# A change to a kernel

A Trainium2 kernel in Tile. Each change is traced through the code before it is run; then its result is given, and at the end why.

## The inputs

From the reference program:

~~~python
D_MODEL = 1024
BATCH = 1
SEQ = 512
DEPTH = 1
MEM_LEN = 256
EPS = 1e-6
BRANCH_WIDTH = 512
N_BRANCH = 3
A_WIDTH = BRANCH_WIDTH
A_HEADS = 8
A_HEAD_DIM = A_WIDTH // A_HEADS
A_CONV = 4
RG_C = 8.0
B_HEADS = 4
B_DK = BRANCH_WIDTH // B_HEADS
B_DV = BRANCH_WIDTH // B_HEADS
B_CONV = 4
B_CHUNK = 64
C_WIDTH = BRANCH_WIDTH
C_GROUP = 16
C_GROUPS = C_WIDTH // C_GROUP
C_STATE = 64
X_HEADS = 4
X_HEAD_DIM = D_MODEL // X_HEADS
D_FF = 3 * D_MODEL
FFN_CONV = 3
IN_SPLITS = (A_WIDTH, A_WIDTH,
             B_HEADS * B_DK, B_HEADS * B_DK,
             B_HEADS * B_DV, B_HEADS * B_DV,
             B_HEADS, B_HEADS,
             C_WIDTH,
             N_BRANCH * D_MODEL)
D_IN = sum(IN_SPLITS)
kernel_name = "hybrid_rglru_deltanet_s5_block"
~~~

The reference program's inputs, by name, type and shape:

~~~text
x: float32 [1, 512, 1024]
mem: float32 [1, 256, 1024]
mix_norm: float32 [1, 1024]
w_in: float32 [1, 1024, 6664]
b_gate: float32 [1, 3072]
a_conv_w: float32 [1, 4, 512]
a_conv_b: float32 [1, 512]
a_w_r: float32 [1, 8, 64, 64]
a_b_r: float32 [1, 512]
a_w_i: float32 [1, 8, 64, 64]
a_b_i: float32 [1, 512]
a_lam: float32 [1, 512]
b_conv_w: float32 [1, 4, 1536]
b_a_log: float32 [1, 4]
b_dt_bias: float32 [1, 4]
b_norm: float32 [1, 128]
c_lam_re: float32 [1, 32, 64]
c_lam_im: float32 [1, 32, 64]
c_log_dt: float32 [1, 32]
c_b_re: float32 [1, 32, 64, 16]
c_b_im: float32 [1, 32, 64, 16]
c_c_re: float32 [1, 32, 16, 64]
c_c_im: float32 [1, 32, 16, 64]
c_d: float32 [1, 512]
c_glu_w: float32 [1, 512, 512]
c_glu_b: float32 [1, 512]
w_branch: float32 [1, 3, 512, 1024]
w_out: float32 [1, 1024, 1024]
xa_norm: float32 [1, 1024]
mem_norm: float32 [1, 1024]
xa_w_q: float32 [1, 1024, 1024]
xa_w_kv: float32 [1, 1024, 2048]
xa_w_o: float32 [1, 1024, 1024]
ffn_norm: float32 [1, 1024]
ffn_w_up: float32 [1, 1024, 6144]
ffn_conv_w: float32 [1, 3, 6144]
ffn_conv_b: float32 [1, 6144]
ffn_w_down: float32 [1, 3072, 1024]
final_norm: float32 [1024]
~~~

## The kernel

This version passes the check below. Parts that the changes do not touch are left out, as marked.

~~~python
from contextlib import ExitStack
import numpy as np
import concourse.bass as bass
import concourse.tile as tile
from concourse import mybir
F32 = mybir.dt.float32
F32R = mybir.dt.float32r
AF = mybir.ActivationFunctionType
ALU = mybir.AluOpType
AX = mybir.AxisListType
EPS = 1e-6
GA_N = (1, 2, 0)
CH = 1.14
LV = 0.91
XW = 14.59
VW = 17.0
GW = 20.0
SPD = 30.0
NW = 16.0
MY = 8.0
RW = 9.69
IY = 2.6
VY = 2.41
RY = 2.6
M0 = 2.86
HY = 2.79
HRW = 2.6
TY = 2.6
NS, NP, WB = 17, 2, 4
WARM = 6
XA, GA, Q_, K_, V_, Z_ = 0, 4, 8, 12, 16, 20
def weight_order():
    o = [("uc", t) for t in range(4)]
    for b in (K_, Q_, V_):
        o += [("in", b + t) for t in range(4)]
        if b == Q_:
            o.insert(-3, ("ba",))
    for t in range(4):
        o += [("in", XA + t), ("in", GA + t)]
    for br in (0, 2, 1):
        gt = lambda mp: [("gate", br * 8 + 2 * mp), ("gate", br * 8 + 2 * mp + 1)]
        ahead = GA_N[br]
        first = [k for mp in range(ahead) for k in gt(mp)]
        if br == 1:
            o += [("wk", m) for m in range(8)]
            o += [("wv", c, kp) for c in range(2) for kp in range(4)]
            o += [("in", Z_ + t) for t in range(4)]
        o += first
        if br == 2:
            o += [("glu", 0), ("glu", 1)]
        for mp in range(4):
            o += (gt(mp) if mp >= ahead else []) + [("br", br, mp)]
    o += [("out", m) for m in range(8)]
    o += [("wq", m) for m in range(8)]
    o += [("wo", m) for m in range(8)]
    for half in range(2):
        for i in range(12 * half, 12 * half + 12):
            o += [("up", i), ("up", 24 + i)]
        if half == 0:
            o += [("down", mp, t) for mp in range(4) for t in range(3)]
        else:
            o += [("dn9", t) for t in range(9)] + [("dn3", t) for t in range(3)]
    return o
ORDER = weight_order()
class Layout:
    def __init__(self, items):
        self.off = {}
        n = 0
        for name, w in items:
            self.off[name] = (n, w)
            n += w
        self.n = n
PAR = Layout([
    ("g_mix", 8), ("g_xa", 8), ("g_mem", 8), ("g_ffn", 8), ("g_fin", 8),
    ("b_gate", 24), ("a_cw", 16), ("a_cb", 4), ("a_br", 4), ("a_bi", 4), ("a_lam", 4),
    ("b_cw", 48), ("b_alog", 4), ("b_dtb", 4), ("b_norm", 1),
    ("c_d", 4), ("glu_b", 4), ("f_cw", 144), ("f_cb", 48),
    ("lam_re", 32), ("lam_im", 32), ("log_dt", 32),
])
CST = Layout([("ident", 128), ("ones", 128), ("triu", 128), ("pm", 128), ("nm", 128),
              ("q32", 64)])
class Kern:
    def __init__(self, ctx, tc, ap):
        self.tc, self.nc, self.ap = tc, tc.nc, ap
        self.sd = tc.nc.sync
        p = lambda name, bufs=1, **k: ctx.enter_context(tc.tile_pool(name=name, bufs=bufs, **k))
        self.cpool = p("const")
        self.raw = p("raw", 3)
        self.whi = p("whi", WB)
        self.wlo = p("wlo", WB)
        self.slots = p("slots", NS)
# ... lines 92 to 101 left out
    def slot(self, name, dt=F32):
        return self.slots.tile([128, 2048], dt, tag="slot", name=name)
    def t512(self, name, dt=F32):
        return self.tmp.tile([128, 512], dt, tag="t", name=name)
    def psm(self, name):
        return self.ps.tile([128, 512], F32, tag="m", name=name)
    def psd(self, name):
        return self.pd.tile([128, 512], F32, tag="d", name=name)
    def par(self, name):
        o, w = PAR.off[name]
        return self.P[:, o:o + w]
    def cst(self, name):
        o, w = CST.off[name]
        return self.C[:, o:o + w]
    def act(self, out, in_, func=AF.Copy, **k):
        return self.nc.scalar.activation(out=out, in_=in_, func=func, **k)
    def tt(self, out, a, b, op, eng=None):
        return (eng or self.nc.vector).tensor_tensor(out=out, in0=a, in1=b, op=op)
    def ts(self, out, a, s1, s2=None, op0=ALU.mult, op1=None, eng=None):
        e = eng or self.nc.vector
        if op1 is None:
            return e.tensor_scalar(out=out, in0=a, scalar1=s1, scalar2=None, op0=op0)
        return e.tensor_scalar(out=out, in0=a, scalar1=s1, scalar2=s2, op0=op0, op1=op1)
    def stt(self, out, a, s, b, op0, op1):
        return self.nc.vector.scalar_tensor_tensor(out=out, in0=a, scalar=s, in1=b, op0=op0, op1=op1)
    def mm(self, out, lhsT, rhs, start, stop):
        return self.nc.tensor.matmul(out, lhsT=lhsT, rhs=rhs, start=start, stop=stop)
    def tr(self, out, in_):
        return self.nc.tensor.transpose(out, in_, self.cst("ident"))
    def start(self, g):
        e = [g, 0.0]
        self.gens.append(e)
        return e
    def pump(self, us):
        for e in list(self.gens):
            e[1] -= us
            while e[1] <= 0:
                try:
                    e[1] += next(e[0]) or 2.6
                except StopIteration:
                    self.gens.remove(e)
                    break
    def drain(self, e):
        while e in self.gens:
            self.pump(1.3)
    def mms(self, ps, ws, xs, first=True, last=True, pump=True):
# ... lines 148 to 159 left out
    def mms3(self, ps, w, e, x, first, last):
        p = self.passes([z[:, e * 128:(e + 1) * 128] for z in w], x)
        for q, (l, r) in enumerate(p):
            self.mm(ps, l, r, first and q == 0, last and q == 2)
    def w_dma(self, upto):
        while self.dma_i < min(upto, len(ORDER)):
            i = self.dma_i
            t = self.raw.tile([128, 1024], F32, tag="raw", name=f"raw{i}")
            self.nc.sync.dma_start(out=t, in_=self.ap["wts"][i])
            self.rawt[i] = t
            self.dma_i += 1
    def w_split(self, upto):
        while self.split_i < min(upto, len(ORDER)):
            i = self.split_i
            self.w_dma(i + 1)
            r = self.rawt.pop(i)
            h = self.whi.tile([128, 1024], F32R, tag="hi", name=f"whi{i}")
            l = self.wlo.tile([128, 1024], F32R, tag="lo", name=f"wlo{i}")
            self.act(h, r)
            self.tt(l, r, h, ALU.subtract)
            self.wt[i] = (h, l)
            self.split_i += 1
    def wnext(self, key, ahead=WB - 1):
        i = self.wi
        assert ORDER[i] == key, (ORDER[i], key)
        self.wi += 1
        self.w_split(i + 1 + ahead)
        self.w_dma(self.split_i + 2)
        return self.wt.pop(i)
    @staticmethod
    def passes(w, x):
        (wh, wl), (xh, xl) = w, x
        return [(wh, xh), (wh, xl), (wl, xh)]
# ... lines 193 to 206 left out
    def split(self, hi, lo, src, scale=1.0):
        if isinstance(scale, float) and scale == 1.0:
            ins = self.act(hi, src)
            self.tt(lo, src, hi, ALU.subtract)
        else:
            ins = self.act(hi, src, scale=scale)
            self.stt(lo, src, scale, hi, ALU.mult, ALU.subtract)
        return ins
    def kx(self, name):
        t = [self.slot(f"{name}{i}") for i in range(2)]
        self.xs = t
        return [t[k // 4][:, (k % 4) * 512:(k % 4 + 1) * 512] for k in range(8)]
    def kslots(self, name, nk=8, n=512, dt=F32R):
        per = 2048 // n
        hs = [self.slot(f"{name}h{i}", dt) for i in range((nk + per - 1) // per)]
        ls = [self.slot(f"{name}l{i}", dt) for i in range((nk + per - 1) // per)]
        v = lambda s, k: s[k // per][:, (k % per) * n:(k % per + 1) * n]
        return [(v(hs, k), v(ls, k)) for k in range(nk)]
    def sumsq(self, acc, k, x, nk, n=512, apart=0, eng=None):
        s = acc if k == 0 else self.t512("sq")[:, :n]
        self.act(s, x, AF.Square)
        if k > 0 and k < nk - apart:
            self.tt(acc, acc, s, ALU.add, eng)
        return s
    def rstd(self, parts, n=512, bc=True, name="r", copy=True, pin=False):
# ... lines 232 to 237 left out
        rt = self.small.tile([128, 4], F32, tag="rt", name="rt")
        self.act(rt[:, :nt], ps[:, :nt], AF.Sqrt, scale=1.0 / 1024, bias=self.eps)
        ins = self.nc.vector.reciprocal(out=rt[:, :nt], in_=rt[:, :nt])
        if pin:
            self.tc.keep_in_program_order(ins)
        if not bc:
            return rt, None
        return rt, self.bcast_rows(rt[:, :nt], name, copy)
    def bcast_rows(self, rt, name, copy=True):
# ... lines 247 to 255 left out
        rb = self.small.tile([128, 512], F32, tag="rb", name="rb", bufs=1)
        self.act(rb[:, :nt * 128], ps[:, :nt * 128])
        return rb
    def run(self):
        nc = self.nc
        cp = self.cpool
        self.P = cp.tile([128, PAR.n], F32, name="par")
        self.C = cp.tile([128, CST.n], F32, name="cst")
        x = self.kx("x")
        self.eps = cp.tile([128, 1], F32, name="eps")
        xin = self.ap["xT"]
        w01 = [self.raw.tile([128, 1024], F32, tag="raw", name=f"raw{i}") for i in range(2)]
# ... lines 268 to 284 left out
        for i in range(NP):
            t = cp.tile([128, 515], F32, name=f"pad{i}")
# ... lines 287 to 293 left out
        hl = [(self.whi.tile([128, 1024], F32R, tag="hi", name=f"whi{i}"),
               self.wlo.tile([128, 1024], F32R, tag="lo", name=f"wlo{i}")) for i in range(2)]
# ... lines 296 to 323 left out
    def mixer(self, x, xg, rb, pss, par5):
# ... lines 325 to 328 left out
        self.mg = None
        self.uperm = self.slot("uperm")
        def s5_delta():
            yield from par5
            yield from self.s5()
            self.s5_done = True
# ... lines 335 to 340 left out
        for k in range(8):
            tk = self.t512("ht")
            self.stt(tk, x[k], self.par("g_mix")[:, k:k + 1], rb, ALU.mult, ALU.mult)
            self.split(*h[k], tk)
        self.kraw, self.qraw, self.vraw = self.slot("kraw"), self.slot("qraw"), self.slot("vraw")
        def qkv_evac(ps, t, rb=None):
            dst, h = {K_: self.kraw, Q_: self.qraw, V_: self.vraw}[t // 4 * 4], t % 4
            a = self.t512("cv")
            w = t - Q_
            self.conv(ps, bcw[:, w * 4:w * 4 + 4], 4, None, a, rb)
            self.act(dst[:, h * 512:(h + 1) * 512], a, AF.Silu)
        for t in list(range(K_, K_ + 4)) + list(range(Q_, Q_ + 4)) + list(range(V_, V_ + 4)):
# ... lines 353 to 355 left out
            if t == K_ + 3:
                self.wg = [cp.tile([128, 256], F32, name=f"wg{i}") for i in range(2)]
                for i in range(2):
                    self.wg_dma(i)
            if t == Q_:
# ... lines 361 to 373 left out
                self.ba = cp.tile([128, 4, 8], F32, name="ba")
# ... lines 375 to 379 left out
        self.ya = self.kslots("ya", 4)
        xfga = self.slot("xfga")
        rgs = []
        for i in range(4):
# ... lines 384 to 391 left out
        hbg = cp.tile([128, 24], F32, name="hbg")
        self.gs(hbg, self.par("b_gate"), 0.5)
        macc = [self.slot("macc0"), self.slot("macc1")]
        mv = lambda m: macc[m // 4][:, (m % 4) * 512:(m % 4 + 1) * 512]
        def gates(br, mp):
            tg = []
            for j in range(2):
                m = 2 * mp + j
                ps = self.group([("gate", br * 8 + m)], h)[0]
                u = self.t512("gu")
                self.act(u, ps, AF.Tanh, scale=0.5, bias=hbg[:, br * 8 + m:br * 8 + m + 1])
                tg.append(u)
            return tg
        for br in (0, 2, 1):
# ... lines 406 to 410 left out
            elif br == 2:
                while not self.s5_done:
                    self.pump(1.3)
                self.glu()
# ... lines 415 to 417 left out
            else:
                while self.mg is None:
                    self.pump(1.3)
                self.mem_keys(mem)
                self.mem_values()
                self.z = self.slot("z")
                for i in range(4):
                    ps = self.group([("in", Z_ + i)], h)[0]
# ... lines 426 to 467 left out
    def delta(self):
        nc = self.nc
        sm = lambda name, w, dt=F32: self.cpool.tile([128, w], dt, name=name)
        hv = lambda t, h: t[:, h * 512:(h + 1) * 512]
        un = lambda t, h, n: t[:, h * 512 + n * 128:h * 512 + n * 128 + 128]
        u4 = lambda t: t.rearrange("p (n c) -> p n c", n=4)
        ktok, vtok = self.slot("ktok"), self.vraw
        ss = sm("ss", 32)
        for ti, (src, dst) in enumerate(((self.kraw, ktok), (self.qraw, None), (self.vraw, vtok))):
# ... lines 477 to 494 left out
        self.ts(nrk, rk, -1.0)
        while not self.dgates_done:
            yield
        beta, g, gc = self.dg
        self.tt(br, beta, rk, ALU.mult)
        self.tt(nbr, br, nrk, ALU.mult)
        while not self.s5_done:
            yield
        keT, qeT, kdec = self.kraw, self.qraw, ktok
        nA, qk = self.slot("nA"), self.slot("qk")
        Rl, gt, kd = sm("Rl", 16), sm("gt", 16), sm("kd", 16)
        Rs = self.slot("R")
        self.sd.dma_start(out=Rs, in_=self.gcd.rearrange("u c -> (u c)").partition_broadcast(128))
        yield RW
        for h in range(4):
            R = E = hv(Rs, h)
            D, DT = self.t512("D"), self.t512("DT")
            gcb = gc[:, h * 4:h * 4 + 4].unsqueeze(2).to_broadcast([128, 4, 128])
            self.tt(u4(DT), u4(R), gcb, ALU.subtract)
            self.tt(u4(D), u4(DT), self.cst("pm").unsqueeze(1).to_broadcast([128, 4, 128]), ALU.add)
            self.tt(u4(DT), u4(DT), self.cst("nm").unsqueeze(1).to_broadcast([128, 4, 128]), ALU.add)
# ... lines 516 to 522 left out
                self.mm(pk[:, c], un(self.kraw, h, n), un(self.kraw, h, n), True, True)
                self.mm(pq[:, c], un(self.kraw, h, n), un(self.qraw, h, n), True, True)
            yield 0.5
            for n in range(4):
                c = slice(n * 128, (n + 1) * 128)
                self.stt(un(nA, h, n), pk[:, c], nbr[:, h * 4 + n:h * 4 + n + 1], D[:, c], ALU.mult, ALU.mult)
            self.tt(hv(qk, h), pq, DT, ALU.mult)
            self.act(gt[:, h * 4:h * 4 + 4], E[:, 127::128])
            self.tt(hv(qeT, h), hv(qeT, h), E, ALU.mult)
            self.tt(hv(keT, h), hv(keT, h), E, ALU.mult)
        self.tt(kd, Rl, gc, ALU.subtract)
        self.act(kd, kd, AF.Exp)
        dA = self.dr.tile([16, 4, 32, 32], F32, name="dA")
        dX = self.dr.tile([2, 16, 4, 32, 16], F32, name="dX")
        av = nA.rearrange("p (u c) -> p u c", u=16)
        for b in range(4):
            self.sd.dma_start(out=dA[:, b].rearrange("u i j -> i u j"), in_=av[32 * b:32 * b + 32, :, 32 * b:32 * b + 32])
        nBX = self.slot("nBX")
        nB, X32, tm = nBX[:, :1024], nBX[:, 1024:1536], nBX[:, 1536:]
        for s in range(2):
            self.sd.dma_start(out=nB[64 * s:64 * s + 64], in_=dA.rearrange("u b i j -> (u b) (i j)"))
        self.gz(X32, 0.0)
        self.gz(X32[0:64, 0:256:17], 1.0)
        self.gz(X32[64:128, 256:512:17], 1.0)
        yield NW
        nc.vector.memset(nB[:, 0::33], 1.0)
        for h in range(4):
            self.tt(u4(hv(ktok, h)), u4(hv(ktok, h)), kd[:, h * 4:h * 4 + 4].unsqueeze(2).to_broadcast([128, 4, 128]), ALU.mult)
        b3 = nB.rearrange("p (i j) -> p i j", i=32)
        x3 = X32.rearrange("p (i j) -> p i j", i=32)
        for i in range(1, 32):
            nj, nc_ = (i, i) if i < 16 else (i + 1, 16)
            o = tm[:, :nj * nc_].rearrange("p (c j) -> p c j", c=nc_)
            self.tt(o, b3[:, i, :nj].unsqueeze(1).to_broadcast([128, nc_, nj]),
                    x3[:, :nj, :nc_].rearrange("p j c -> p c j"), ALU.mult)
            nc.vector.tensor_reduce(out=x3[:, i, :nc_], in_=o, axis=AX.X, op=ALU.add)
            if i % 3 == 0 or i > 16:
                yield IY
        self.sd.dma_start(out=dX.rearrange("s u b i j -> (s u b) (i j)"), in_=X32)
        while not self.br0_done:
            yield
        X = self.slot("X")
        self.gz(X, 0.0)
        xv = X.rearrange("p (u c) -> p u c", u=16)
        for b in range(4):
            for s in range(2):
                c = 32 * b + 16 * s
                nc.gpsimd.dma_start(out=xv[32 * b:32 * b + 32, :, c:c + 16], in_=dX[s, :, b].rearrange("u i j -> i u j"))
        Z = self.slot("Zi")
        self.sub_done = True
        yield XW
        for h in range(4):
            nc.vector.transpose(hv(Z, h), hv(X, h))
        msk = self.cst("q32")
        u8 = lambda t: t.rearrange("p (u c) -> p u c", u=8)
        sec = lambda t: t.rearrange("p (k s c) -> p k s c", s=2, c=32)[:, :, 1, :]
        Qt = []
        for gi in range(2):
            ps = self.psd("Qp")
            for u in range(8):
                uu = gi * 8 + u
                self.mm(ps[:96, u * 64:(u + 1) * 64].rearrange("p (k c) -> p k c", c=32),
                        un(nA, uu // 4, uu % 4)[:, :96], sec(un(Z, uu // 4, uu % 4)), True, True)
            yield LV
            Q = self.t512("Qt")
            self.tt(u8(Q[:96]), u8(ps[:96]), msk[:96].unsqueeze(1).to_broadcast([96, 8, 64]), ALU.mult)
            Qt.append(Q)
        for gi in range(2):
            ps = self.psd("Zp")
            for u in range(8):
                uu = gi * 8 + u
                self.mm(ps[:96, u * 64:(u + 1) * 64], un(X, uu // 4, uu % 4)[:96, :96], Qt[gi][:96, u * 64:(u + 1) * 64], True, True)
            yield LV
            zs = Z[:96, gi * 1024:(gi + 1) * 1024].rearrange("p (u k s c) -> p u k s c", u=8, s=2, c=32)[:, :, :, 1, :]
            self.tt(zs, zs, ps[:96].rearrange("p (u k c) -> p u k c", u=8, c=32), ALU.add)
        lo, up = slice(0, 64), slice(64, 128)
        lo8 = lambda t, g: t[lo, g * 1024:(g + 1) * 1024].rearrange("p (u c) -> p u c", u=8)
        for gi in range(2):
            ps = self.psd("trx")
            for u in range(8):
                self.nc.tensor.transpose(ps[lo, u * 64:(u + 1) * 64], un(Z, 2 * gi + u // 4, u % 4)[lo, lo], self.cst("ident")[lo, lo])
            yield LV
            self.act(lo8(X, gi)[:, :, lo], u8(ps[lo]))
        Qt = []
        for gi in range(2):
            ps = self.psd("Qp")
            for u in range(8):
                h, n = 2 * gi + u // 4, u % 4
                self.mm(ps[lo, u * 64:(u + 1) * 64], un(nA, h, n)[up, lo], un(Z, h, n)[up, up], True, True)
            yield LV
            Q = self.t512("Qt")
            self.act(Q[lo], ps[lo])
            Qt.append(Q)
        for gi in range(2):
            ps = self.psd("Zp")
            for u in range(8):
                self.mm(ps[lo, u * 64:(u + 1) * 64], un(X, 2 * gi + u // 4, u % 4)[lo, lo], Qt[gi][lo, u * 64:(u + 1) * 64], True, True)
            yield LV
            self.act(lo8(Z, gi)[:, :, up], u8(ps[lo]))
# ... lines 622 to 627 left out
        S = None
        vt = lambda n: vtok.rearrange("p (h n c) -> p h n c", h=4, n=4)[:, :, n, :]
        for n in range(4):
# ... lines 631 to 659 left out
            if n < 3:
# ... lines 661 to 667 left out
                S = Sn
# ... lines 669 to 679 left out
        self.tt(o3, o3, rqn, ALU.mult)
        while not self.z_done:
            yield
        yb = self.kslots("yb", 4)
        z3 = self.z.rearrange("p (h n c) -> p h n c", h=4, n=4)
        full = self.slot("ybf")
        for n in range(4):
            self.tt(ov(n), ov(n),
# ... lines 688 to 697 left out
    def gt(self, out, a, b, op):
        return self.pin(self.nc.gpsimd.tensor_tensor(out=out, in0=a, in1=b, op=op))
    def gs(self, out, a, s1, s2=None, op0=ALU.mult, op1=None):
        return self.pin(self.ts(out, a, s1, s2, op0, op1, eng=self.nc.gpsimd))
    def gz(self, out, v=0.0):
        return self.pin(self.nc.gpsimd.memset(out, v))
    def pin(self, ins):
        self.tc.keep_in_program_order(ins)
        return ins
    def exp(self, out, x, k, r, e):
        M = 12582912.0
# ... lines 709 to 724 left out
    def delta_gates(self):
        sm = lambda name, w: self.cpool.tile([128, w], F32, name=name)
# ... lines 727 to 742 left out
        yield SPD
        self.pin(self.nc.vector.reciprocal(out=s, in_=s))
        self.gt(s, s, t[:, w], ALU.mult)
        self.gt(s2, s, s, ALU.mult)
# ... lines 747 to 771 left out
        self.gcd = self.dr.tile([16, 128], F32, name="gcd")
        self.sd.dma_start(out=self.gcd, in_=gT)
        self.dg = beta, g, gc
        self.dgates_done = True
    def wg_dma(self, i):
        self.sd.dma_start(out=self.wg[i % 2], in_=self.ap["wrg"][i])
    def rglru(self, i, xf, ga):
        nc = self.nc
# ... lines 780 to 805 left out
    def s5_params(self):
        nc = self.nc
        s5p = self.slot("s5p")
        _o = [0]
        def sm(w):
            o = _o[0]
            _o[0] += w
            assert _o[0] <= 2048
            return s5p[:, o:o + w]
        self.s5P = self.cpool.tile([128, 304], F32, name="s5P")
        self.BC = self.slot("BC")
        lr, li, ld = self.par("lam_re"), self.par("lam_im"), self.par("log_dt")
        W = 32
        dt, x, th, k, r = (sm(W) for _ in range(5))
        rho, tnh, sn, hs, cs, ar1, t1, t2 = (sm(W) for _ in range(8))
        gt, gs = self.gt, self.gs
        self.exp(dt, ld, x, th, k)
        gt(x, lr, dt, ALU.mult)
        gt(th, li, dt, ALU.mult)
        M = 12582912.0
        gs(k, th, 0.15915494309189535, M, ALU.mult, ALU.add)
        gs(k, k, -M, None, ALU.add)
        c1 = float(np.float32(6.28125))
        c2 = float(np.float32(0.0019350051879882812))
        c3 = float(np.float32(2 * np.pi - 6.28125 - 0.0019350051879882812))
        for j, c in enumerate((c1, c2, c3)):
            gs(t1, k, -c)
            gt(r, t1, r if j else th, ALU.add)
        gs(r, r, 3.1415925, -3.1415925, ALU.min, ALU.max)
        self.exp(rho, x, t1, t2, dt)
        yield 0
        self.sd.dma_start(out=self.BC, in_=self.ap["bc"])
        self.pin(self.act(tnh, x, AF.Tanh, scale=0.5))
        self.pin(self.act(sn, r, AF.Sin))
        self.pin(self.act(hs, r, AF.Sin, scale=0.5))
        gt(hs, hs, hs, ALU.mult)
        gs(hs, hs, 2.0)
        gs(cs, hs, -1.0, 1.0, ALU.mult, ALU.add)
        gs(t1, rho, 1.0, None, ALU.add)
        gt(tnh, t1, tnh, ALU.mult)
        gt(ar1, tnh, cs, ALU.mult)
        gt(ar1, ar1, hs, ALU.subtract)
        AR, AI = sm(5 * W), sm(5 * W)
        a3, i3 = AR.rearrange("p (t g) -> p t g", t=5), AI.rearrange("p (t g) -> p t g", t=5)
        self.gz(a3[:, 0], 1.0)
        self.gz(i3[:, 0], 0.0)
        gs(a3[:, 1], ar1, 1.0, None, ALU.add)
        gt(i3[:, 1], rho, sn, ALU.mult)
        T1, T2 = sm(4 * W), sm(4 * W)
        def cmul(outr, outi, xr, xi, yr, yi, n):
            v = lambda t: t[:, :n * W].rearrange("p (t g) -> p t g", t=n)
            b = lambda t: t.unsqueeze(1).to_broadcast([128, n, W])
            gt(v(T1), xr, b(yr), ALU.mult)
            gt(v(T2), xi, b(yi), ALU.mult)
            gt(outr, v(T1), v(T2), ALU.subtract)
            gt(v(T1), xr, b(yi), ALU.mult)
            gt(v(T2), xi, b(yr), ALU.mult)
            gt(outi, v(T1), v(T2), ALU.add)
        for n in (1, 2):
            cmul(a3[:, n + 1:2 * n + 1], i3[:, n + 1:2 * n + 1], a3[:, 1:n + 1], i3[:, 1:n + 1], a3[:, n], i3[:, n], n)
        fr, fi, dn = (sm(W) for _ in range(3))
        ai = i3[:, 1]
        gt(dn, lr, lr, ALU.mult)
        gt(t1, li, li, ALU.mult)
        gt(dn, dn, t1, ALU.add)
        yield 10
        self.pin(nc.vector.reciprocal(out=dn, in_=dn))
        gt(t1, ar1, lr, ALU.mult)
        gt(t2, ai, li, ALU.mult)
        gt(t1, t1, t2, ALU.add)
        gt(fr, t1, dn, ALU.mult)
        gt(t1, ai, lr, ALU.mult)
        gt(t2, ar1, li, ALU.mult)
        gt(t1, t1, t2, ALU.subtract)
        gt(fi, t1, dn, ALU.mult)
        FR, FI = sm(4 * W), sm(4 * W)
        v4 = lambda t: t.rearrange("p (t g) -> p t g", t=4)
        cmul(v4(FR), v4(FI), a3[:, 0:4], i3[:, 0:4], fr, fi, 4)
        lo, up = slice(0, 64), slice(64, 128)
        Q1, Q2 = T1, T2
        gs(Q1[lo], FR[lo], 1.0)
        gs(Q1[up], FI[up], 1.0)
        gs(Q2[lo], FI[lo], -1.0)
        gs(Q2[up], FR[up], 1.0)
        self.s5Q = (Q1, Q2)
        self.s5G = [self.slot("G0"), self.slot("G1")]
        for g in self.s5G:
            self.gz(g, 0.0)
        c4 = self.s5P[:, :64].rearrange("p (s q) -> p s q", s=4)
        pa = self.s5P[:, 64:256].rearrange("p (k t q) -> p k t q", k=3, t=4)
        ev = lambda t: t.rearrange("p (q s) -> p s q", s=2)
        evt = lambda t: t[:, 1:5].rearrange("p t (q s) -> p s t q", s=2)
        for rows, s in ((lo, 0), (up, 1)):
            gs(c4[rows, 0], ev(a3[:, 4])[rows, s], 1.0)
            gs(c4[rows, 1], ev(i3[:, 4])[rows, s], -1.0)
            gs(c4[rows, 2], ev(i3[:, 4])[rows, s], 1.0)
            gs(c4[rows, 3], ev(a3[:, 4])[rows, s], 1.0)
            gs(pa[rows, 0], evt(a3)[rows, s], 1.0)
            gs(pa[rows, 1], evt(i3)[rows, s], -1.0)
            gs(pa[rows, 2], evt(a3)[rows, s], -1.0)
        for _ in range(3):
            gt(t1, sn, sn, ALU.mult)
            gt(t2, sn, cs, ALU.mult)
            gs(cs, t1, -2.0, 1.0, ALU.mult, ALU.add)
            gs(sn, t2, 2.0)
            gt(rho, rho, rho, ALU.mult)
        gt(t1, cs, cs, ALU.mult)
        gt(t2, sn, sn, ALU.mult)
        gt(t1, t1, t2, ALU.add)
        gs(t1, t1, -0.5, 1.5, ALU.mult, ALU.add)
        gt(cs, cs, t1, ALU.mult)
        gt(sn, sn, t1, ALU.mult)
        for rows, s in ((lo, 0), (up, 1)):
            for z, t in enumerate((cs, sn, rho)):
                gs(self.s5P[rows, 256 + 16 * z:272 + 16 * z], ev(t)[rows, s], 1.0)
    def s5_tables(self):
        gt, gs = self.gt, self.gs
        u_re, u_im, rho = (self.s5P[:, 256 + 16 * z:272 + 16 * z] for z in range(3))
        rot = self.slot("rot")
        C, S, K1, K2 = (t.rearrange("p (q m) -> p q m", q=16) for t in
                        (rot[:, :1024], rot[:, 1024:], self.t512("k1"), self.t512("k2")))
        self.s5R = (C, S, rho)
        self.gz(C[:, :, 0], 1.0)
        self.gz(S[:, :, 0], 0.0)
        gs(C[:, :, 1], u_re, 1.0)
        gs(S[:, :, 1], u_im, 1.0)
        n = 1
        while n < 63:
            w = min(n, 63 - n)
            a, b = slice(1, w + 1), slice(n + 1, n + w + 1)
            bc = lambda t: t[:, :, n:n + 1].to_broadcast([128, 16, w])
            k1, k2 = K1[:, :, :w], K2[:, :, :w]
            gt(k1, C[:, :, a], bc(C), ALU.mult)
            gt(k2, S[:, :, a], bc(S), ALU.mult)
            gt(C[:, :, b], k1, k2, ALU.subtract)
            gt(k1, C[:, :, a], bc(S), ALU.mult)
            gt(k2, S[:, :, a], bc(C), ALU.mult)
            gt(S[:, :, b], k1, k2, ALU.add)
            n += w
    def s5(self):
        nc = self.nc
        lo, up = slice(0, 64), slice(64, 128)
        Br, Bi, CC = (self.BC[:, i * 512:(i + 1) * 512] for i in range(3))
        Cr, Ci = (self.BC[:, 1536 + i * 256:1792 + i * 256].rearrange("p (q c) -> p q c", c=16) for i in range(2))
        ud = self.dr.tile([32, 16, 4, 128], F32, name="ud")
        for i in range(4):
            self.sd.dma_start(out=ud[8 * i:8 * i + 8].rearrange("g c j n -> (g c) (j n)"),
                                in_=self.uperm[:, i * 512:(i + 1) * 512])
        Q1, Q2 = self.s5Q
        self.act(CC[up], CC[up], scale=-1.0)
        yield VW
        Vt = self.slot("Vt0")
        G = self.s5G
        for e in range(4):
            g8 = slice(8 * e, 8 * e + 8)
            o, tv = (t.rearrange("p (g t c) -> p g t c", g=8, t=4) for t in (Vt[:, e * 512:(e + 1) * 512], self.t512("s5t")))
            pv = lambda p: p.rearrange("p (t g) -> p g t", t=4)[:, g8, ::-1].unsqueeze(3).to_broadcast([128, 8, 4, 16])
            mv = lambda m: m.rearrange("p (g c) -> p g c", g=32)[:, g8].unsqueeze(2).to_broadcast([128, 8, 4, 16])
            self.tt(o, pv(Q1), mv(Br), ALU.mult)
            self.tt(tv, pv(Q2), mv(Bi), ALU.mult)
            self.tt(o, o, tv, ALU.add)
            yield 2.6
            if e == 0:
                U = self.slot("U")
                udv = ud.rearrange("(q s) c j n -> s c j q n", s=2)
                for s in range(2):
                    for j in range(4):
                        self.sd.dma_start(out=U[64 * s + 16 * j:64 * s + 16 * j + 16, :].rearrange("c (q n) -> c q n", n=128),
                                            in_=udv[s, :, j])
        c4 = self.s5P[:, :64].rearrange("p (o i q) -> p o i q", o=2, i=2)
        pa = self.s5P[:, 64:256].rearrange("p (k t q) -> p k t q", k=3, t=4)
        Ve, Wd = self.slot("Ve"), self.slot("Wd")
        ve, wd = (t.rearrange("p (i q n) -> p i q n", i=2, n=64) for t in (Ve, Wd))
        for e in range(5):
            if e < 4:
                ps = self.psd("trv")
                for u in range(4):
                    q = 4 * e + u
                    self.tr(ps[:, u * 128:(u + 1) * 128], Vt[:, q * 128:(q + 1) * 128])
            if e > 0:
                pvs = [self.psd("pv5") for _ in range(2)]
                for i in range(2):
                    for u in range(4):
                        q = 4 * (e - 1) + u
                        self.mm(pvs[i][:, u * 128:(u + 1) * 128],
                                G[q // 8][:, (q % 8) * 256 + i * 128:(q % 8) * 256 + i * 128 + 128],
                                U[:, q * 128:(q + 1) * 128], True, True)
                    yield VY
            else:
                yield VY
            if e < 4:
                g4 = G[e // 2].rearrange("p (q i s k) -> p q i s k", q=8, i=2, s=2)[:, 4 * (e % 2):4 * (e % 2) + 4]
                p4 = ps.rearrange("p (q i k) -> p q i k", q=4, i=2)
                for s, rows in enumerate((lo, up)):
                    self.act(g4[rows, :, :, s], p4[rows])
            if e > 0:
                q4 = slice(4 * (e - 1), 4 * e)
                pn = [t.rearrange("p (q r n) -> p r q n", q=4, r=2) for t in pvs]
                for i in range(2):
                    self.act(ve[:, i, q4], pn[i][:, 0])
                ta, tb = (self.t512(n).rearrange("p (o q n) -> p o q n", o=2, q=4) for n in ("wa", "wb"))
                bc = lambda c: c.unsqueeze(3).to_broadcast([128, 2, 4, 64])
                b2 = lambda v: v.unsqueeze(1).to_broadcast([128, 2, 4, 64])
                self.tt(ta, bc(c4[:, :, 0, q4]), b2(ve[:, 0, q4]), ALU.mult)
                self.tt(tb, bc(c4[:, :, 1, q4]), b2(ve[:, 1, q4]), ALU.mult)
                self.tt(ta, ta, tb, ALU.add)
                for i in range(2):
                    self.tt(wd[:, i, q4], ta[:, i], pn[i][:, 1], ALU.add)
            yield VY
        T = self.slot("T")
        F = [self.slot("F0"), self.slot("F1")]
        for t in F + [T]:
            self.gz(t, 0.0)
        kd = self.dr.tile([16, 32, 4, 16], F32, name="kd5")
        pk = self.psd("pk5")
        for q in range(16):
            self.mm(pk[:, q * 32:(q + 1) * 32], Vt[:, q * 128:(q + 1) * 128], CC[:, q * 32:(q + 1) * 32], True, True)
            if q % 2:
                yield 1.3
        ks = self.t512("ks")
        self.act(ks, pk)
        kv = kd.rearrange("c (q s) t d -> s c q t d", s=2)
        for s in range(2):
            for j in range(4):
                r0 = 64 * s + 16 * j
                self.sd.dma_start(out=kv[s, :, :, 3 - j],
                                  in_=ks[r0:r0 + 16].rearrange("c (q s d) -> c s q d", q=16, s=2)[:, s])
        f5 = [t.rearrange("p (q s t c) -> p s q t c", q=16, s=2, t=4) for t in F]
        for k, e in ((0, 0), (1, 0), (0, 1), (1, 1)):
            q8 = slice(8 * e, 8 * e + 8)
            ta, tb = (self.t512(n).rearrange("p (q t c) -> p q t c", q=8, t=4) for n in ("fa", "fb"))
            pv = lambda i: pa[:, i].rearrange("p t q -> p q t")[:, q8].unsqueeze(3).to_broadcast([128, 8, 4, 16])
            cv = lambda c: c[:, q8].unsqueeze(2).to_broadcast([128, 8, 4, 16])
            self.tt(ta, pv(k), cv(Cr), ALU.mult)
            self.tt(tb, pv(k + 1), cv(Ci), ALU.mult)
            for s, rows in enumerate((lo, up)):
                self.tt(f5[k][rows, s, q8], ta[rows], tb[rows], ALU.add)
            yield 2.6
        t5 = T.rearrange("p (q s t d) -> p s q t d", q=16, s=2, t=4)
        for s in range(2):
            for j in range(4):
                r0 = 64 * s + 16 * j
                self.sd.dma_start(out=t5[r0:r0 + 16, s, :, j:], in_=kv[s, :, :, 0:4 - j])
        C, S, rho = self.s5R
        fl = lambda t: t.rearrange("p q m -> p (q m)")
        for e in range(4):
            q4 = slice(4 * e, 4 * e + 4)
            ta, tb, tg = (self.t512(n).rearrange("p (o q n) -> p o q n", o=2, q=4) for n in ("ra", "rb5", "rg5"))
            b2 = lambda t: t[:, q4].unsqueeze(1).to_broadcast([128, 2, 4, 64])
            D = self.t512("D5")[:, :256].rearrange("p (q m) -> p q m", q=4)
            self.gz(D[:, :, 0], 0.0)
            self.gs(D[:, :, 1:], rho[:, q4].unsqueeze(2).to_broadcast([128, 4, 63]), 1.0)
            w4, w4x = wd[:, :, q4], wd[:, ::-1, q4]
            self.tt(ta, b2(C), w4, ALU.mult)
            self.tt(tb, b2(S), w4x, ALU.mult)
            self.tt(wd[:, 0, q4], ta[:, 0], tb[:, 0], ALU.add)
            self.tt(wd[:, 1, q4], ta[:, 1], tb[:, 1], ALU.subtract)
            yield TY
            for o in range(2):
                nc.vector.tensor_tensor_scan(out=fl(tg[:, o]), data0=fl(D), data1=fl(wd[:, o, q4]),
                                             initial=0.0, op0=ALU.mult, op1=ALU.add)
            yield TY
            self.tt(ta, b2(C), tg, ALU.mult)
            self.tt(tb, b2(S), tg[:, ::-1], ALU.mult)
            self.tt(wd[:, 0, q4], ta[:, 0], tb[:, 0], ALU.subtract)
            self.tt(wd[:, 1, q4], ta[:, 1], tb[:, 1], ALU.add)
            yield TY
        yield HRW
        Y = T
        yd = self.dr.tile([32, 16, 4, 128], F32, name="yd")
        for e in range(4):
            q4 = slice(4 * e, 4 * e + 4)
            H = [self.t512(f"H{i}") for i in range(2)]
            h4 = [t.rearrange("p (q r n) -> p r q n", q=4, r=2) for t in H]
            ta, tb = (self.t512(n).rearrange("p (o q n) -> p o q n", o=2, q=4)[:, :, :, :63] for n in ("ha", "hb"))
            bc = lambda i: c4[:, :, i, q4].unsqueeze(3).to_broadcast([128, 2, 4, 63])
            b2 = lambda i: wd[:, i, q4, :63].unsqueeze(1).to_broadcast([128, 2, 4, 63])
            self.tt(ta, bc(0), b2(0), ALU.mult)
            self.tt(tb, bc(1), b2(1), ALU.mult)
            self.tt(ta, ta, tb, ALU.add)
            for o in range(2):
                self.gz(h4[o][:, 0, :, 0], 0.0)
                self.act(h4[o][:, 0, :, 1:], wd[:, o, q4, :63])
                self.act(h4[o][:, 1, :, 0], ve[:, o, q4, 0])
                self.tt(h4[o][:, 1, :, 1:], ta[:, o], ve[:, o, q4, 1:], ALU.add)
            yield HY
            ps = self.psd("py5")
            for u in range(4):
                c = slice((4 * e + u) * 128, (4 * e + u + 1) * 128)
                d = slice(u * 128, (u + 1) * 128)
                self.mm(ps[:, d], T[:, c], U[:, c], True, False)
                self.mm(ps[:, d], F[0][:, c], H[0][:, d], False, False)
                self.mm(ps[:, d], F[1][:, c], H[1][:, d], False, True)
                yield 0.65
            self.act(Y[:, e * 512:(e + 1) * 512], ps)
        ydv = yd.rearrange("(q s) c j n -> s c j q n", s=2)
        for s in range(2):
            for j in range(4):
                r0 = 64 * s + 16 * j
                self.sd.dma_start(out=ydv[s, :, j], in_=Y[r0:r0 + 16].rearrange("c (q n) -> c q n", n=128))
        yp = self.slot("yp")
        yield 5
        us = []
        for i in range(4):
            self.sd.dma_start(out=yp[:, i * 512:(i + 1) * 512],
                                in_=yd[8 * i:8 * i + 8].rearrange("g c j n -> (g c) (j n)"))
            uu = self.t512("uu")
            self.sd.dma_start(out=uu, in_=ud[8 * i:8 * i + 8].rearrange("g c j n -> (g c) (j n)"))
            us.append(uu)
        yield 5
        self.ygs = self.kslots("ygs", 4)
        for i in range(4):
            c = slice(i * 512, (i + 1) * 512)
            self.stt(yp[:, c], us[i], self.par("c_d")[:, i:i + 1], yp[:, c], ALU.mult, ALU.add)
            self.act(yp[:, c], yp[:, c], AF.Gelu_apprx_tanh)
            self.split(*self.ygs[i], yp[:, c])
            yield 1.3
    def glu(self):
        hb = self.cpool.tile([128, 4], F32, name="hglu")
# ... lines 1125 to 1140 left out
    def mem_keys(self, mem):
        self.ks = self.kslots("ks", 8, 256)
        for m in range(8):
            ps = self.group([("wk", m)], self.mg, n=256)[0]
            self.drain(mem)
            t = self.t512("kt")[:, :256]
            self.tt(t, ps[:, :256], self.rbm[:, :256], ALU.mult)
            self.split(*self.ks[m], t)
    def mem_values(self):
        vs = [[self.slot(f"vs{a}{b}", F32R) for b in range(1)] for a in range(2)]
        vh, vl = self.vs = vs[0][0], vs[1][0]
        for c in range(2):
            pss = [self.psm("psv") for _ in range(2)]
            for kp in range(4):
                w = self.wnext(("wv", c, kp))
                for k2 in range(2):
                    k = kp * 2 + k2
                    a = [t[:, k2 * 512:(k2 + 1) * 512] for t in w]
                    for mt in range(2):
                        b = [t[:, mt * 128:(mt + 1) * 128] for t in self.mg[k]]
# ... lines 1161 to 1166 left out
    def attention(self):
# ... lines 1168 to 1170 left out
        vh, vl = self.vs
        rt, _ = self.rstd([acc], bc=False)
        sc16 = self.small.tile([128, 4], F32, tag="sc16", name="sc16")
        self.ts(sc16, rt, 1.0 / 16)
        qs, os_ = {}, {}
        nmx, sums = (self.cpool.tile([128, 16], F32, name=n) for n in ("nmx", "sums"))
        def two(name):
            t = self.slot(name, F32R)
            c = lambda i: t[:, i * 512:(i + 1) * 512]
            return [(c(0), c(1)), (c(2), c(3))]
# ... lines 1181 to 1228 left out
        for h in range(4):
# ... lines 1230 to 1234 left out
            self.start(head(h))
        while self.gens:
            self.pump(1.3)
        self.residual("wo", [os_[k // 2][k % 2] for k in range(8)], 1.0, "g_ffn")
        self.ffn()
    def ffn(self):
# ... lines 1241 to 1285 left out
        def products(th, order):
            for m, k in order:
                self.mms3(v(th, m), ws[k], m, [t[:, half[th]] for t in act[9 + k]],
                          k == 0 and m % 2 == 0, k == 2 and m % 2 == 1)
        def add(th, ms):
            parts = [accs[th]]
            for m in ms:
                xm = self.x[m][:, half[th]]
                self.tt(xm, v(th, m), xm, ALU.add)
                s = self.sumsq(accs[th], m, xm, 8, 256, apart=1 + th, eng=nc.gpsimd)
                if m >= 7 - th:
                    parts.append(s)
                self.act(xm, xm, scale=self.par("g_fin")[:, m:m + 1])
            return parts
        def out(th, rb, ms, pin=False):
            for m, n in ms:
                xm = self.xs[m // 4].rearrange("p (m n) -> p m n", m=4)[:, m % 4:m % 4 + n, half[th]]
                ins = self.tt(xm, xm, rb.unsqueeze(1).to_broadcast([128, n, 256]), ALU.mult)
                if pin:
                    self.tc.keep_in_program_order(ins)
                nc.sync.dma_start(out=self.ap["out"][:, m:m + n, half[th]], in_=xm)
        dummy = self.small.tile([128, 4], F32, tag="rt", name="dummy")
# ... lines 1308 to 1313 left out
        _, rb0 = self.rstd(parts, n=256, copy=False)
        out(0, rb0, ((0, 2), (2, 2), (4, 2)))
        products(1, [(m, k) for m in range(4, 8) for k in range(3)])
        rt, _ = self.rstd(add(1, range(4, 8)), n=256, bc=False, pin=True)
        rb1 = self.bcast_rows(rt[:, :2], "r", copy=False)
        out(0, rb0, ((6, 2),), True)
        out(1, rb1, ((0, 1), (1, 1), (2, 2), (4, 2), (6, 2)))
    def mem_prep(self):
        nc = self.nc
        while not self.sub_done:
            yield
        yield M0
        mg = self.kslots("mg", 8, 256)
        acc = self.t512("macc")[:, :256]
        mt = self.slot("mem")
        nc.scalar.dma_start(out=mt, in_=self.ap["memT"])
        yield MY
# ... lines 1331 to 1338 left out
        self.mg = mg
        rt, _ = self.rstd([acc], n=256, bc=False)
        yield RY
        rb = self.bcast_rows(rt[:, :2], "rm")
        self.rtm = self.cpool.tile([128, 2], F32, name="rtm")
        self.rbm = self.cpool.tile([128, 256], F32, name="rbm")
        nc.vector.tensor_copy(self.rtm, rt[:, :2])
        nc.vector.tensor_copy(self.rbm, rb[:, :256])
def body(tc, ap):
    with ExitStack() as ctx:
        Kern(ctx, tc, ap).run()
def tiles_of(inputs):
    f = lambda a: np.ascontiguousarray(a, dtype=np.float32)
    w_in, w_br, w_glu = inputs["w_in"][0], inputs["w_branch"][0], inputs["c_glu_w"][0]
    kv, up, dn = inputs["xa_w_kv"][0], inputs["ffn_w_up"][0], inputs["ffn_w_down"][0]
    def lt(w, c0, k0=0, nk=8):
        return w[k0 * 128:(k0 + nk) * 128, c0:c0 + 128].reshape(nk, 128, 128).transpose(1, 0, 2)
    out = np.empty((len(ORDER), 128, 1024), np.float32)
    for i, key in enumerate(ORDER):
# ... lines 1358 to 1372 left out
        elif t == "wk":
            o.reshape(128, 8, 128)[:] = lt(kv, key[1] * 128)
        elif t == "wv":
            c, kp = key[1:]
            o.reshape(128, 2, 512)[:] = kv[kp * 256:(kp + 1) * 256, 1024 + c * 512:1024 + (c + 1) * 512].reshape(2, 128, 512).transpose(1, 0, 2)
        elif t == "up":
            o.reshape(128, 8, 128)[:] = lt(up, key[1] * 128)
# ... lines 1380 to 1397 left out
    def put(name, a):
        o, w = CST.off[name]
        c[:, o:o + w] = a
# ... lines 1401 to 1409 left out
def host_arrays(inputs):
    inputs = {k: np.asarray(v) for k, v in inputs.items()}
    par = np.zeros((128, PAR.n), np.float32)
    def put(name, a):
        o, w = PAR.off[name]
        par[:, o:o + w] = np.asarray(a).reshape(128, w)
# ... lines 1416 to 1429 left out
    put("b_alog", np.tile(inputs["b_a_log"][0], (128, 1)))
    put("b_dtb", np.tile(inputs["b_dt_bias"][0], (128, 1)))
# ... lines 1432 to 1436 left out
    put("lam_re", np.tile(inputs["c_lam_re"][0].T, (2, 1)))
    put("lam_im", np.tile(inputs["c_lam_im"][0].T, (2, 1)))
    put("log_dt", np.tile(inputs["c_log_dt"][0], (128, 1)))
# ... lines 1440 to 1444 left out
    two = lambda a: np.tile(a.reshape(64, 512), (2, 1))
    c_re, c_im = inputs["c_c_re"][0], inputs["c_c_im"][0]
    cc = np.concatenate([c.transpose(2, 0, 1).reshape(64, 512) for c in (c_re, c_im)], axis=0)
    cs = [c.reshape(16, 2, 16, 64).transpose(1, 3, 0, 2).reshape(128, 256) for c in (c_re, c_im)]
    bc = np.concatenate([two(inputs["c_b_re"][0].transpose(1, 0, 2)), two(inputs["c_b_im"][0].transpose(1, 0, 2)), cc] + cs, axis=1)
    tr = lambda a: np.ascontiguousarray(a.T.reshape(8, 128, -1).transpose(1, 0, 2))
    return {
# ... lines 1452 to 1456 left out
        "wrg": np.ascontiguousarray(wrg.transpose(2, 0, 1, 3)).reshape(4, 128, 256),
        "bc": np.ascontiguousarray(bc),
    }
def kernel(**inputs):
    import concourse.bacc as _bacc
    from concourse.bass_utils import run_bass_kernel_spmd as _run
    arrays = host_arrays(inputs)
    nc = _bacc.Bacc("TRN2", target_bir_lowering=False, num_devices=1, dynamic_dma_scratch_size=4096)
    ap = {n: nc.dram_tensor(n, a.shape, F32, kind="ExternalInput").ap() for n, a in arrays.items()}
    ap["out"] = nc.dram_tensor("out", (128, 8, 512), F32, kind="ExternalOutput").ap()
    with tile.TileContext(nc, schedule_with_timeline_sim=True) as tc:
        body(tc, ap)
    r = _run(nc, [arrays], core_ids=[0])
    o = r.results[0]["out"]
    return np.ascontiguousarray(o.transpose(1, 0, 2).reshape(1024, 512).T).reshape(1, 512, 1024)
~~~

## The check

Each version is built for the chip and then run in the instruction-level simulator with its race detector on. The run must end, and the outputs must be finite and agree with the reference within bounds. A version can fail by a data race, a semaphore race, a deadlock, NaN or inf, wrong values, a read of memory that it has not written, or a refusal by the build. The simulator fills memory that was never written with NaN and refuses most reads of bytes that still belong to an earlier tile. Tile gives a tile its slot at its first write; tiles of one tag take their slots in the order in which the code first writes them, while other ready work may be reordered; a deadlock over slots is found when the kernel is built.

## Change 1, to the kernel above

~~~diff
--- before.py
+++ after.py
@@ -12,20 +12,20 @@
 GA_N = (1, 2, 0)
 CH = 1.14
 LV = 0.91
-XW = 14.59
-VW = 17.0
+XW = 20.0
+VW = 13.0
 GW = 20.0
 SPD = 30.0
-NW = 16.0
+NW = 24.0
 MY = 8.0
 RW = 9.69
-IY = 2.6
+IY = 2.0
 VY = 2.41
 RY = 2.6
 M0 = 2.86
 HY = 2.79
-HRW = 2.6
-TY = 2.6
+HRW = 7.0
+TY = 2.0
 NS, NP, WB = 17, 2, 4
 WARM = 6
 XA, GA, Q_, K_, V_, Z_ = 0, 4, 8, 12, 16, 20
@@ -868,7 +868,7 @@
         gt(dn, lr, lr, ALU.mult)
         gt(t1, li, li, ALU.mult)
         gt(dn, dn, t1, ALU.add)
-        yield 10
+        yield 14
         self.pin(nc.vector.reciprocal(out=dn, in_=dn))
         gt(t1, ar1, lr, ALU.mult)
         gt(t2, ai, li, ALU.mult)
@@ -922,25 +922,27 @@
         gt, gs = self.gt, self.gs
         u_re, u_im, rho = (self.s5P[:, 256 + 16 * z:272 + 16 * z] for z in range(3))
         rot = self.slot("rot")
-        C, S, K1, K2 = (t.rearrange("p (q m) -> p q m", q=16) for t in
-                        (rot[:, :1024], rot[:, 1024:], self.t512("k1"), self.t512("k2")))
+        C, S = (t.rearrange("p (q m) -> p q m", q=16) for t in (rot[:, :1024], rot[:, 1024:]))
         self.s5R = (C, S, rho)
         self.gz(C[:, :, 0], 1.0)
         self.gz(S[:, :, 0], 0.0)
         gs(C[:, :, 1], u_re, 1.0)
         gs(S[:, :, 1], u_im, 1.0)
-        n = 1
-        while n < 63:
+        self.s5_double(1, 16, gt)
+    def s5_double(self, n, top, tt):
+        C, S, _ = self.s5R
+        K1, K2 = (self.t512(z).rearrange("p (q m) -> p q m", q=16) for z in ("k1", "k2"))
+        while n < top:
             w = min(n, 63 - n)
             a, b = slice(1, w + 1), slice(n + 1, n + w + 1)
             bc = lambda t: t[:, :, n:n + 1].to_broadcast([128, 16, w])
             k1, k2 = K1[:, :, :w], K2[:, :, :w]
-            gt(k1, C[:, :, a], bc(C), ALU.mult)
-            gt(k2, S[:, :, a], bc(S), ALU.mult)
-            gt(C[:, :, b], k1, k2, ALU.subtract)
-            gt(k1, C[:, :, a], bc(S), ALU.mult)
-            gt(k2, S[:, :, a], bc(C), ALU.mult)
-            gt(S[:, :, b], k1, k2, ALU.add)
+            tt(k1, C[:, :, a], bc(C), ALU.mult)
+            tt(k2, S[:, :, a], bc(S), ALU.mult)
+            tt(C[:, :, b], k1, k2, ALU.subtract)
+            tt(k1, C[:, :, a], bc(S), ALU.mult)
+            tt(k2, S[:, :, a], bc(C), ALU.mult)
+            tt(S[:, :, b], k1, k2, ALU.add)
             n += w
     def s5(self):
         nc = self.nc
@@ -1012,9 +1014,8 @@
                 for i in range(2):
                     self.tt(wd[:, i, q4], ta[:, i], pn[i][:, 1], ALU.add)
             yield VY
-        T = self.slot("T")
         F = [self.slot("F0"), self.slot("F1")]
-        for t in F + [T]:
+        for t in F:
             self.gz(t, 0.0)
         kd = self.dr.tile([16, 32, 4, 16], F32, name="kd5")
         pk = self.psd("pk5")
@@ -1041,11 +1042,9 @@
             for s, rows in enumerate((lo, up)):
                 self.tt(f5[k][rows, s, q8], ta[rows], tb[rows], ALU.add)
             yield 2.6
-        t5 = T.rearrange("p (q s t d) -> p s q t d", q=16, s=2, t=4)
-        for s in range(2):
-            for j in range(4):
-                r0 = 64 * s + 16 * j
-                self.sd.dma_start(out=t5[r0:r0 + 16, s, :, j:], in_=kv[s, :, :, 0:4 - j])
+        for n, top in ((16, 32), (32, 63)):
+            self.s5_double(n, top, lambda *a: self.pin(self.tt(*a)))
+            yield TY
         C, S, rho = self.s5R
         fl = lambda t: t.rearrange("p q m -> p (q m)")
         for e in range(4):
@@ -1070,6 +1069,13 @@
             self.tt(wd[:, 0, q4], ta[:, 0], tb[:, 0], ALU.subtract)
             self.tt(wd[:, 1, q4], ta[:, 1], tb[:, 1], ALU.add)
             yield TY
+        T = self.slot("T")
+        self.gz(T, 0.0)
+        t5 = T.rearrange("p (q s t d) -> p s q t d", q=16, s=2, t=4)
+        for s in range(2):
+            for j in range(4):
+                r0 = 64 * s + 16 * j
+                self.sd.dma_start(out=t5[r0:r0 + 16, s, :, j:], in_=kv[s, :, :, 0:4 - j])
         yield HRW
         Y = T
         yd = self.dr.tile([32, 16, 4, 128], F32, name="yd")
~~~

### Trace

**Step 1. Hunks in order.**
- Constants: XW 14.59→20, VW 17→13, NW 16→24, IY and TY 2.6→2.0, HRW 2.6→7.0. They are only yielded to `pump`, so they move the order in which generators are traced.
- `s5_params`: `yield 10` → `yield 14`, before the pinned reciprocal.
- `s5_tables`: K1 and K2 (tag "t") move into the new `s5_double(n, top, tt)`. The gpsimd part stops at 16.
- `s5`: `T = self.slot("T")` and its zeroing leave the place after F0/F1.
- `s5`: the eight DMAs kv→T are removed there. Two calls `s5_double(16, 32)` and `s5_double(32, 63)` are inserted on VectorE, pinned.
- `s5`: T, its `gz` and its DMAs return after the scan loop, before `yield HRW`. Tag "slot", 17 buffers.

**Step 2. Does the split recurrence fill the same columns?**
First call, n=1: w=1, writes column 2. n=2: w=2, columns 3..4. n=4: 5..8. n=8: 9..16. Then n=16 and `while n < 16` ends. Second call: w=min(16,47)=16, reads 1..16 and column 16, writes 17..32, n=32. Third call: w=min(32,31)=31, reads 1..31 and column 32, writes 33..63, n=63, end. Columns 0 and 1 come from `gz` and `gs`. All 64 columns exist before `self.tt(ta, b2(C), w4, ALU.mult)`.

**Step 3. Do the names and arguments resolve?**
`s5_double` unpacks `self.s5R`, set before the first call. `gt(out, a, b, op)` matches the calls. The lambda passes four arguments to `self.tt`, which returns the instruction for `pin`. In `s5` the loop variable `n` is new, and later uses of `n` are inside generator expressions of their own scope. `kv`, `ks`, `lo` and `up` are not rebound before the moved DMAs. Each resolves.

**Step 4. Are the VectorE operands legal?**
C, S, k1 and k2 are SBUF fp32, shape [128,16,w] on all 128 partitions, so both inputs start in quadrant 0. The 16×64 view of K1 needs 1024 columns, while `t512` gives 512.

That last sentence needs correction by arithmetic: `self.t512(z).rearrange("p (q m) -> p q m", q=16)` gives m=32, because 512/16=32. The largest w is 31, in the third call, and `K1[:, :, :31]` fits. The C and S views are 1024/16=64 wide. No bound is crossed, and the shapes agree.

**Step 5. Can the vector doubling read stale columns or race?**
The second call reads columns that gpsimd wrote, and the third reads columns that the second wrote. These are tracked tile accesses of `rot`, k1 and k2, so Tile inserts the waits, including VectorE read-after-write. The Trainium skill's VectorE page says the DRAIN alone does not make such a read safe; here a semaphore does. The first reads of `rot` in `s5` are later in code than its writers. Ordered.

**Step 6. Does the tmp tag overfill?**
Each call takes k1 and k2, whose last uses are inside that call, with no new "t" tile between them in the call. The removed call-site took the same two. The buffer count of `tmp` is in the left-out part of `__init__`. The live need at this point is two, and the scan loop itself keeps ta, tb, tg and D, which is four.

**Step 7. Are T's bytes complete before they are read?**
`self.gz(T, 0.0)` covers all 2048 columns, then for j=0 the DMA writes t=0..3 and for j=3 only t=3, from kd5, filled by the earlier DMAs out of `ks`. The first read is `self.mm(ps[:, d], T[:, c], U[:, c], True, False)`, later in code. Zeroing, DMA and matmul overlap on tracked bytes. The value HRW cannot change correctness here. kd5 has no new writer. The contents are right.

**Step 8. Which slots are held when T asks for one?**
T's first write now follows the scan loop. Everything `s5` still needs with T is U (`U[:, c]`), Ve (`ve[:, o, q4, 1:]`), Wd (`wd[:, i, q4, :63]`), F0 and F1: five tiles whose last uses are in the H loop, and that loop needs T. BC, Vt0, G0, G1 and rot are dead by then.

Outside `s5`: x has 2 slots (`kx`); h has 8 chunks at four per slot, hi and lo, so 4 slots; kraw, qraw and vraw are 3, and delta keeps them as keT, qeT and vtok. That is 9+5=14. `ktok` is taken in `delta` before `while not self.s5_done: yield`, which suggests that delta's first part runs beside `s5`. With it the sum is 15.

**Step 9. What of the main line can be written before T in code order?**
Count pump time from the start of `s5`. Before: 17 + 4×2.6 + 14×2.41 ≈ 61, then T. After: 13 + 10.4 + 33.7 + 8×1.3 + 4×2.6 + 2×2 + 12×2 ≈ 106. The main line after the uc groups has twelve K/Q/V groups. `yield 0.65` for three matmuls suggests about 5.2 a group, so about 62, and after them the XA/GA groups. So T formerly came around the last V group, before `xfga` and `ya`. Now it comes about eight groups later, after the first `rglru` calls. The pump amount in `mms` and the start of the generators are left out, so this is an estimate.

**Step 10. Is that order satisfiable?**
With 15 held, `xfga` makes 16, and `ya` needs a hi and a lo slot: 17 and 18. `xfga` is shared by the four `rglru` calls, which produce `ya`, so it is likely still held when `ya` asks for its second slot. Unless `xfga` is released first, the second `ya` slot must wait for U, Ve, Wd, F0 or F1. U, F0 and F1 wait for the H loop's matmuls, which need T; Ve and Wd wait for that loop's VectorE and ScalarE reads. T is later than `ya` in the tag's order. That is likely a cycle.

Without `ktok` in the set the sum is 14+1+2=17. Then `ya` fits, `xfga` is released after the fourth `rglru`, and T takes its slot. The lines that start delta (375 to 379) are left out. The gate inside delta would be pointless if delta simply followed `s5`, which points to the first case.

**Step 11. Did the old order avoid it?**
Old T had its slot at about 61. Later `xfga` and `ya` could wait for U and F, whose readers needed nothing younger except `py5` operands already placed. `yp` comes after the H loop, where U, Ve, Wd and F0/F1 are free. The old order had no such cycle; the move removes that protection.

**Step 12. Do the other yields matter?**
NW, XW and IY act after `s5_done` in delta. nA, qk, R, nBX, X and Zi keep their relative order, and the waits on `br0_done` are unchanged. No further finding there.

**Step 13. Weighing.**
Arithmetic, shapes and data order hold. The riskiest change is T's later place in the order of the slot tag. On the estimated interleaving, T falls behind `xfga` and both `ya` slots while five `s5` tiles are still held for the H loop, with 18 needed of 17. The forecast is a slot deadlock found at build, with considerable doubt because the start of delta and the pump rate are in left-out lines.

Verdict before the run: it deadlocks (chance of passing: 46 in 100).

### Result

The version deadlocked.

~~~text
DeadlockException: Deadlock detected!
Tile Zi_3142 (needed by I-3310, InstStreamTranspose from kernel.py::575) is waiting for a slot of tag 'slot' of pool 'slots' (bufs=17); all of that tag's slots are held by X_3132, hh0_433, hh1_434, hl0_435, hl1_436, kraw_469, ksh0_3244, ksl0_3245, ktok_1298, macc0_1864, macc1_1865, mgh0_3170, mgl0_3171, nA_2400, qk_2401, qraw_470, vraw_471.
Tile ps_wk_3543 (needed by I-3550, InstMatmult from kernel.py::128) is waiting for a slot of tag 'm' of pool 'psm' (bufs=4); all of that tag's slots are held by ps_wk_3291, ps_wk_3350, ps_wk_3416, ps_wk_3482.
Tile whi60_3587 (needed by I-3589, InstActivation from kernel.py::117) is waiting for a slot of tag 'hi' of pool 'whi' (bufs=4); all of that tag's slots are held by whi56_3351, whi57_3417, whi58_3483, whi59_3544.
Tile raw63_3655 (needed by I-3656, InstDMACopy from kernel.py::168) is waiting for a slot of tag 'raw' of pool 'raw' (bufs=3); all of that tag's slots are held by raw60_3487, raw61_3548, raw62_3591.
If the tiles on a line above must be live at the same time, raise bufs= for their tag or give some of them another tag.
  line 1473, in kernel: with tile.TileContext(nc, schedule_with_timeline_sim=True) as tc:
~~~

## Trying a fix

The trace forecast a deadlock around `T`, `xfga` and `ya`; the message names another. `Zi` wants a slot for the transpose of `X`, and 17 are held: thirteen older tiles and `X` among them, plus `mgh0`, `mgl0`, `ksh0`, `ksl0`. `delta` sets `sub_done` before `yield XW`, so `mem_prep` and then `mem_keys` run during that pause. `XW` raised from 14.59 to 20 let the key slots be written before `Zi`. They last until attention; `mg` is needed by the remaining `wk` groups. Those four `ps_wk` tiles likely cannot be evacuated because their `kt` tiles follow `Qt`, which needs `Zi`, in tag "t". The other three lines follow from that. A repair must place `Zi` before memory work starts; raising `sub_done` after the transposes does so for any `XW`.

~~~diff
--- before.py
+++ after.py
@@ -570,8 +570,8 @@
                 nc.gpsimd.dma_start(out=xv[32 * b:32 * b + 32, :, c:c + 16], in_=dX[s, :, b].rearrange("u i j -> i u j"))
         Z = self.slot("Zi")
-        self.sub_done = True
         yield XW
         for h in range(4):
             nc.vector.transpose(hv(Z, h), hv(X, h))
+        self.sub_done = True
         msk = self.cst("q32")
         u8 = lambda t: t.rearrange("p (u c) -> p u c", u=8)
~~~

`Zi` is then first written before any `mg`, `mem` or `ks` tile. The thirteen older tiles counting `X`, then `Zi`, two `mg` tiles and `mem`, make 17. One key tile can follow `mem`; the other must wait for `delta` to release a tile, and its solve is now further ahead. The new risk is a later memory phase beside the chunk loop, whose slots and "t" tiles are partly left out, and a second fault hidden so far. That leaves moderate confidence. Chance of passing: 66 in 100.

The patched version passed the check.

The run confirms that `Zi` ahead of the memory tiles removes the deadlock; it does not prove the "t"-tag link, which rests on left-out pumping. The patched version was not run on a chip. It cures the fault, giving up the traced overlap of memory work with `yield XW`. "A repair must place `Zi` before memory work starts" is too strong: `Zi` written after the two `mg` tiles but ahead of the key slots makes 16 held, or 17 while `mem` is live, and both fit.

## Why change 1 failed

The deciding rule is the check's: a tile takes its slot at its first write, and tiles of one tag are first written in code order. `self.slot("Zi")` reserves nothing, so a flag raised between that call and the first write lets the main line's longer-lived tiles in. Before the change, the shorter XW likely protected these lines; no run restored XW alone.

On a chip. The build stops while the instructions are being ordered, so no program exists and nothing reaches a chip.

The trace in hindsight. The trace forecast a deadlock by a wrong cause. Steps 8 to 11 and 13 blame T, "with 18 needed of 17", but neither T nor `U`, `Ve`, `Wd`, `F0`, `F1`, `xfga` or `ya` is in the held list. The order had already got past them to `X`, `mg` and `ks`. Those steps rested on an estimated pump rate and left-out generator starts.

Step 12 is false in "No further finding there": XW lies between `sub_done` and the first write of `Zi`.

Step 8 also counts two slots for `x`, but the last printed reads of `x` in `mixer` stand before the K/Q/V groups; if no left-out line reads it later, the 18 of Step 10 would be 16. Step 13 is false in "The riskiest change is T's later place". The patched version keeps T's place and passes, so that place does not deadlock there. Step 1 places the old `T = self.slot("T")` after F0/F1; that call stood before them, and only the zeroing came after. The sums of about 61 and 106 in Step 9 recount correctly.

To carry over. When a change lets more code be traced between a flag that releases another generator and a tile's first write, as a longer wait there does, list which long-lived tiles of the same tag the other generators and the main line can first write in that gap, and count the held slots at that write.
